# A change to a kernel

A Trainium2 kernel in raw Bass. Each change is traced through the code before it is run; then its result is given, and at the end why.

## The inputs

From the reference program:

~~~python
D_MODEL = 1024
BATCH = 1
SEQ = 1024
DEPTH = 1
N_ATTN_HEADS = 8
HEAD_DIM = 64
ATTN_WIDTH = N_ATTN_HEADS * HEAD_DIM
CONV_GROUPS = 8
CONV_WIDTH = 512
CONV_K = 3
D_FF = 4 * D_MODEL
PLE_DIM = 256
Q_BLOCK = 128
EPS = 1e-6
SPLIT_SIZES = (ATTN_WIDTH, ATTN_WIDTH, ATTN_WIDTH, CONV_WIDTH, CONV_WIDTH, CONV_WIDTH, D_MODEL, D_MODEL)
SPLIT_POINTS = tuple(int(v) for v in np.cumsum(SPLIT_SIZES)[:-1])
D_IN = sum(SPLIT_SIZES)
DEPTH_2 = 2
N_MEM = 256
BLOCK_Q = 128
MIX_WIDTH = D_MODEL
MEM_WIDTH = D_MODEL // 4
MAIN_WIDTH = MIX_WIDTH - MEM_WIDTH
MEM_HEADS = 4
MEM_DIM = MEM_WIDTH // MEM_HEADS
MLA_V = 64
MLA_HEADS = MAIN_WIDTH // MLA_V
MLA_NOPE = 64
MLA_ROPE = 32
MLA_QK = MLA_NOPE + MLA_ROPE
Q_LORA = 384
KV_LORA = 256
ROPE_THETA = 10000.0
MAX_POS_OFFSET = 4096
FOX_DIM = 64
FOX_HEADS = MAIN_WIDTH // FOX_DIM
N_A = (DEPTH_2 + 1) // 2
N_B = DEPTH_2 // 2
A_IN = Q_LORA + KV_LORA + MLA_ROPE + MEM_WIDTH + MIX_WIDTH
_drawn_inputs = setup_inputs
def setup_inputs(seed=0):
    out = dict(first_inputs(seed))
    for name, value in second_inputs(seed + 1).items():
        if name != "x":
            out[name + "_2"] = value
    return out
def setup_inputs(seed=0):
    import zlib
    import numpy as np
    out = dict(_drawn_inputs(seed))
    spreads = {}
    factors = {'g_ple': 8.0,
     'norm_pre_2': 5.145,
     'norm_post_2': 7.744,
     'mem_norm_2': 8.0,
     'q_norm_a_2': 8.0,
     'kv_norm_a_2': 8.0}
    for name, (base, spread) in spreads.items():
        noise = np.random.default_rng([zlib.crc32(name.encode()), seed]).standard_normal(out[name].shape)
        drawn = base * np.exp(spread * noise) if base else spread * noise
        out[name] = __import__('jax').numpy.asarray(drawn.astype(out[name].dtype))
    for name, factor in factors.items():
        out[name] = (out[name] * factor).astype(out[name].dtype)
    return out
~~~

## The kernel

This version passes the check below. Parts that the changes do not touch are left out, as marked.

~~~python
from contextlib import ExitStack
import numpy as np
import concourse.bass as bass
from concourse import mybir
F32 = mybir.dt.float32
F32R = mybir.dt.float32r
I32 = mybir.dt.int32
ALU = mybir.AluOpType
ACT = mybir.ActivationFunctionType
AX = mybir.AxisListType
P = 128
S = 1024
D = 1024
KT = D // P
HALF = 512
N_MEM = 256
EPS = 1e-6
SB_PAIRS = 4
CONV_TILES = 4
FF = 4 * D
FF_CHUNK = 256
MLA_HEADS = 12
FOX_PAIRS = 6
# ... lines 24 to 32 left out
C_INV, C_OFF, C_SIGN, C_SHIFT = 1548, 1549, 1550, 1551
# ... lines 34 to 36 left out
V_PRE2, V_POST2, V_MEM = 40, 56, 72
# ... lines 38 to 46 left out
TOTAL_SLABS = sum(N_SLABS.values())
class Tally:
# ... lines 49 to 52 left out
    def take(self, what, k=1):
        before = self.now(what)
        self.counts[what if isinstance(what, str) else id(what)] = before + k
        return before
    def next(self, what, k=1):
        return self.take(what, k) + k
def program(nc, wall, vecs, consts, xt, pt, memt, pos, spill_x, spill_o, spill_out, spill_gate, out):
# ... lines 60 to 73 left out
    wh = sb("wh", [P, 2, KT, P], F32R)
    wl = sb("wl", [P, 2, KT, P], F32R)
    with nc.sbuf_tensor("xold_t", [P, KT, S], F32) as xold_t, nc.sbuf_tensor("z_t", [P, KT, S], F32) as z_t:
# ... lines 77 to 81 left out
    hh = sb("hh", [P, KT, S], F32R)
    hl = sb("hl", [P, KT, S], F32R)
# ... lines 84 to 94 left out
    gate_t = z_t
# ... lines 96 to 147 left out
    trig = at(18, "trig", [P, S], F32)
    qf = at(19, "qf", [P, S], F32)
    ang = [at(26, "ang0", [P, S], F32), at(19, "ang1", [P, S], F32), at(18, "ang2", [P, S], F32)]
# ... lines 151 to 156 left out
    y_h, y_l = at(0, "y_h", [P, KT, S], F32R), at(8, "y_l", [P, KT, S], F32R)
    gt, gt_late = ([at(u + i, f"gt{u + i}", [P, S], F32) for i in range(2)] for u in (1, 16))
    go = [at(22 + i, f"go{i}", [P, S], F32) for i in range(4)]
    ps = ctx.enter_context(nc.psum_tensor("ps", [P, 2, S], F32))
# ... lines 161 to 163 left out
    init_in, p_in, m_in, pos_in, xold_in = map(sem, ("init_in", "p_in", "m_in", "pos_in", "xold_in"))
    x_in = [sem(f"x_in{k}") for k in range(KT)]
    raw_in, out_in = [sem(f"raw_in{i}") for i in range(2)], [sem(f"out_in{i}") for i in range(4)]
    ot_out, spill_done, end_out = map(sem, ("ot_out", "spill_done", "end_out"))
    w_high, w_split, slab_begun, work_done = map(sem, ("w_high", "w_split", "slab_begun", "work_done"))
    work_free = [sem(f"work_free{i}") for i in range(2)]
    act_end, dve_end, act_chain, dve_chain = map(sem, ("act_end", "dve_end", "act_chain", "dve_chain"))
    const_ready = sem("const_ready")
    high_ready, tile_ready, tile_split = map(sem, ("high_ready", "tile_ready", "tile_split"))
    sq_ready, sq_used, rt_ready, diag_ready = map(sem, ("sq_ready", "sq_used", "rt_ready", "diag_ready"))
    nt_ready, nh_ready, norm_ready = map(sem, ("nt_ready", "nh_ready", "norm_ready"))
    upd_ready, final_ready = map(sem, ("upd_ready", "final_ready"))
# ... lines 176 to 183 left out
    table_ready, sin_ready, qn_ready, rope_ready = map(sem, ("table_ready", "sin_ready", "qn_ready", "rope_ready"))
    row_done = sem("row_done")
    ahead_ready, fox_ready = map(sem, ("ahead_ready", "fox_ready"))
    gate_out, gate_in = [sem(f"gate_out{i}") for i in range(2)], sem("gate_in")
    silu_ready = sem("silu_ready")
# ... lines 189 to 195 left out
    for pair in range(SB_PAIRS):
# ... lines 197 to 205 left out
        pair, u = divmod(step, NU // SB_PAIRS)
# ... lines 207 to 214 left out
    def attention_steps(heads, pieces):
        table, group = pieces
        steps = []
        for n in range(4 * heads + 1):
            h, c = divmod(n, 4)
            following = h // group + 1
            if group == heads:
                piece = table.get(n)
            else:
                piece = table.get((h % group, c)) if following * group < heads else None
# ... lines 225 to 231 stand in the diff
        return [(0, min(keys, HALF))] + ([(HALF, keys)] if keys > HALF else [])
    @block.sync
    def _(sp):
        sp.dma_start(con[:], consts).then_inc(init_in, 16)
        sp.dma_start(vec[:], vecs).then_inc(init_in, 16)
# ... lines 237 to 247 left out
        for k in range(KT):
            sp.wait_ge(final_ready, k + 1)
# ... lines 250 to 252 left out
    def _(pool):
        def split(s, slab_words):
            loaded, begun, high = slab_words
            pool.wait_ge(raw_in[s], loaded)
            if begun is not None:
                pool.wait_ge(slab_begun, begun)
            pool.tensor_tensor(wh[:, s, :, :], raw[:, s, :, :], ones.unsqueeze(1).broadcast_to([P, KT, P]), ALU.mult).then_inc(w_high, 1)
            pool.wait_ge(w_high, high)
            pool.tensor_tensor(wl[:, s, :, :], raw[:, s, :, :], wh[:, s, :, :].bitcast(F32), ALU.subtract).then_inc(w_split, 1)
# ... lines 262 to 266 left out
        if TOTAL_SLABS % 2:
            last = TOTAL_SLABS - 1
            split(0, (8 * last + 16, last, last + 1))
    @block.tensor
    def _(pe):
        t = Tally()
        def work():
            w = t.take("work")
            if w >= 2:
                pe.wait_ge(work_free[w % 2], w // 2)
            return w, w % 2
        def evacuated(w):
            pe.wait_ge(work_free[w % 2], w // 2 + 1)
        def slab():
            s = t.take("slab")
            pe.wait_ge(w_split, s + 1)
            t.fresh = True
            return s % 2
        def proj(w, sl, ks, rh, rl, n=S, ready=None):
            halves = [(a, min(a + HALF, n)) for a in range(0, n, HALF)]
            for i, k in enumerate(ks):
                if ready:
                    ready(i)
                for j, (lw, r) in enumerate(((wh, rh), (wh, rl), (wl, rh))):
                    for a, b in halves:
                        m = pe.matmul(ps[:, w, a:b], lw[:, sl, k, :], r[:, i, a:b],
                                      start=(i == 0 and j == 0), stop=(i == len(ks) - 1 and j == 2))
                        if t.fresh:
                            m.then_inc(slab_begun, 1)
                            t.fresh = False
            m.then_inc(work_done, 1)
        def product(ks, rh, rl, n=S, ready=None, sl=None):
            sl = slab() if sl is None else sl
# ... lines 300 to 305 stand in the diff
                m = pe.transpose(ps[:, slot, j * P:(j + 1) * P], src[:, j * P:(j + 1) * P], ident)
            m.then_inc(work_done, 1)
            return w
        def square_sums(k, ktiles, n, bank=0):
            pe.wait_ge(sq_ready, t.next(sq_ready))
            if k == 0:
                pe.matmul(ob[:, bank, 0:8], zero_r[:, :].bitcast(F32), ones[:, 0:8], start=True, stop=True, skip_group_check=True)
            at_slot = t.take("sq") % 2
            for j in range(n // P):
                m = pe.matmul(ob[:, bank, j:j + 1], sq[at_slot][:, j * P:(j + 1) * P], ones[:, 0:1],
                              start=False, stop=True, skip_group_check=True)
            m.then_inc(sq_used, 1)
        def norm_row(n):
            pe.wait_ge(diag_ready, t.next(diag_ready))
            for a in range(0, n, HALF):
                b = min(a + HALF, n)
                m = pe.matmul(row[:, a:b], ones, diag[:, a:b], start=True, stop=True)
            m.then_inc(row_done, 1)
# ... lines 324 to 333 left out
        def norm_tiles(ktiles):
            base = t.take(norm_ready, ktiles)
            return lambda i: pe.wait_ge(norm_ready, base + i + 1)
        pe.wait_ge(init_in, 32)
        pe.wait_ge(const_ready, 1)
        norm_stats(KT, S)
        ready = norm_tiles(KT)
        def sb_project(piece, pair):
            if piece == "vt":
# ... lines 343 to 349 stand in the diff
                return
            if a == 0:
                if number > 0:
                    pe.wait_ge(piece_free, number)
                if piece != "vt":
                    t.sb_slab = slab()
            for k in range(a, b):
# ... lines 357 to 359 left out
                for j, (lw, r) in enumerate(((wh, hh), (wh, hl), (wl, hh))):
                    for c in range(0, S, HALF):
                        m = pe.matmul(ps[:, PIECE_SLOT, c:c + HALF], lw[:, t.sb_slab, k, :], r[:, k, c:c + HALF],
                                      start=(k == 0 and j == 0), stop=(k == KT - 1 and j == 2))
                        if t.fresh:
                            m.then_inc(slab_begun, 1)
# ... lines 366 to 392 left out
        def av(u):
            pair, chunk, kb, first, n = SB_UNITS[u]
            pe.wait_ge(pwl_ready, u + 1)
            if first_of_chunk(u):
                if t.now("chunks") > 0:
                    pe.wait_ge(o_ready, t.now("chunks"))
                t.take("chunks")
                if chunk == 0 and pair > 0:
                    pe.wait_ge(piece_free, 4 * pair)
                clear(ob)
            v = vs[pair % 2]
            for h in range(2):
                for a, r in ((0, pw_h), (1, pw_h), (0, pw_l[u % 3])):
# ... lines 406 to 412 stand in the diff
        logits(0)
        clear(aux)
        for step in range(NU + 3):
            if step >= 3:
# ... lines 417 to 435 left out
        for m in range(KT):
# ... lines 437 to 439 left out
            product(range(4), o_h, o_l, sl=sl, ready=(lambda i: pe.wait_ge(o_in, 32)) if m == 0 else None)
# ... lines 441 to 443 left out
        def from_split(ktiles):
            base = t.take(tile_split, ktiles)
            return lambda i: pe.wait_ge(tile_split, base + i + 1)
        ready = from_split(KT)
        with_sums(lambda m: product(range(KT), hh, hl, ready=ready if m == 0 else None))
        norm_row(S)
        norm_stats(KT, S)
# ... lines 451 to 460 stand in the diff
                    sl = slab()
                    for m in range(4):
                        product([2 * m, 2 * m + 1], f_h[(c - 1) % 2], f_l[(c - 1) % 2], sl=sl,
                                ready=(lambda i: pe.wait_ge(tile_split, b + i + 1)) if q == m == 0 else None)
                        if c == nch and 4 * q + m >= 2:
                            square_sums(4 * q + m - 2, KT, S)
        for m in range(KT - 2, KT):
            square_sums(m, KT, S)
        norm_row(S)
        norm_stats(KT, S)
        nready = norm_tiles(KT)
        ready = from_split(2)
        for q in range(2):
            sl = slab()
# ... lines 475 to 485 stand in the diff
        for layer in range(2):
            for j in range(2):
                product(range(KT), m_h, m_l, n=N_MEM, ready=ready)
                ready = None
            for j in range(2):
                w = product(range(KT), m_h, m_l, n=N_MEM)
                evacuated(w)
                transposes(mv, 2)
        norm_row(S)
        ready = norm_tiles(KT)
        def attend(heads, pieces, project, q_of, k_of, v_of, rows, keys_of, causal, bias=None):
            def scores(n, qi):
# ... lines 498 to 504 left out
                if bias:
                    if qi == 0:
                        pe.wait_ge(ahead_ready, t.next(ahead_ready))
# ... lines 508 to 516 left out
                m.then_inc(work_done, 1)
            def turn(n, j):
                if j == 0:
                    pe.wait_ge(pn_ready, t.next(pn_ready, 2))
# ... lines 521 to 530 left out
            def values(n, g, j):
# ... lines 532 to 537 left out
                last = j == keys_of(c) // 256 - 1
# ... lines 539 to 546 left out
            for now, before, piece, following in attention_steps(heads, pieces):
# ... lines 548 to 559 left out
                for j in range(groups):
                    values(before, turned[j], j)
                    if j + 2 < groups:
                        turned.append(turn(before, j + 2))
        def memory_attention(layer, ready):
            product_pair(ready)
            attend(4, MEMORY[layer], lambda piece, group: product(range(KT), hh, hl),
# ... lines 567 to 607 stand in the diff
            if piece == "q":
                state["slab"] = slab()
                product(range(3), cq_h, cq_l, sl=state["slab"], ready=readyq if h == 0 else None)
            elif piece == "kv":
                state["kv"] = product(range(3, 5), ckv_h, ckv_l, sl=state["slab"], ready=readykv if h == 0 else None)
            else:
                evacuated(state["kv"])
                transposes(kvf, 8)
        for piece in ("q", "kv", "vt"):
# ... lines 617 to 622 left out
        ready = norm_tiles(KT)
        memory_attention(1, ready)
        product(range(KT), hh, hl)
        def fox_piece(piece, pair):
            if piece == "vt":
                evacuated(state["v"])
                transposes(fvt, 8)
            else:
                state[piece] = product(range(KT), hh, hl)
        for piece in ("q", "k", "v", "vt"):
            fox_piece(piece, 0)
# ... lines 634 to 639 stand in the diff
    ccol = lambda c, rows=slice(0, P): con[rows, c:c + 1]
    LO, HI = slice(0, 64), slice(64, P)
    @block.scalar
    def _(act):
        t = Tally()
        def work():
            w = t.take("work")
            act.wait_ge(work_done, w + 1)
            return w, w % 2
        def skip(n=1):
            t.take("work", n)
        def evacuated(w):
            act.wait_ge(work_free[w % 2], w // 2 + 1)
        def chain(ins):
            ins.then_inc(act_chain, 1)
            act.wait_ge(act_chain, t.next(act_chain))
        def copy(out_, in_, scale=1.0):
            return act.activation(out_, in_, ACT.Copy, scale=scale)
        def take_out(dst, func=ACT.Copy, n=S, **kw):
            w, slot = work()
            act.activation(dst, ps[:, slot, 0:n], func, **kw).then_inc(work_free[slot], 1)
            return w
# ... lines 662 to 666 left out
        def roots(n, d, bank=0, after=0):
            act.wait_ge(sq_used, t.now(sq_used) - after)
            act.activation(rt[bank][:, 0:n // P], ob[:, bank, 0:n // P], ACT.Sqrt, bias=ccol(C_EPS), scale=1.0 / d).then_inc(rt_ready, 1)
        def norm_stats(src, ktiles, n, d, ready=None):
# ... lines 671 to 675 left out
        def take_out_with_square(dst):
            w, slot = work()
            square(ps[:, slot, :])
            copy(dst, ps[:, slot, :]).then_inc(work_free[slot], 1)
        def norm_tiles(ktiles, n, dst):
            for k in range(ktiles):
                act.wait_ge(nt_ready, t.next(nt_ready))
                copy(dst[:, k, :], nt[k % 2][:, 0:n]).then_inc(nh_ready, 1)
        def updated():
            base = t.take(upd_ready, KT)
            return lambda i: act.wait_ge(upd_ready, base + i + 1)
        def q_pair(q):
            w, slot = work()
            copy(q[LO, 0, :], ps[LO, slot, :], SCALE_64)
            copy(q[HI, 1, :], ps[HI, slot, :], SCALE_64).then_inc(high_ready, 1)
# ... lines 691 to 694 left out
        def sb_take(piece, pair, slot, free):
            if piece == "q":
                q = pads[pair % 2][0]
                copy(q[LO, 0, :], ps[LO, slot, :], SCALE_64)
                copy(q[HI, 1, :], ps[HI, slot, :], SCALE_64).then_inc(high_ready, 1)
            elif piece == "k":
                copy(ks[pair % 2][0][:, :], ps[:, slot, :]).then_inc(high_ready, 1)
            elif piece == "v":
                copy(vts[pair % 2][:, :], ps[:, slot, :]).then_inc(free, 1)
            else:
                copy(vs[pair % 2][0][:, :, :], ps[:, slot, :].rearrange("p (k f) -> p k f", k=8)).then_inc(high_ready, 1)
        for piece in ("q", "k", "v", "vt"):
            w, slot = work()
            sb_take(piece, 0, slot, work_free[slot])
        for step in range(NU + 4):
# ... lines 710 to 725 left out
            if 0 <= m < NU:
# ... lines 727 to 730 left out
                copy(sp_h[m % 2][:, :, 0:nm_], eb[m % 3][:, :, 0:nm_]).then_inc(sph_ready, 1)
            if 0 <= b < NU:
# ... lines 733 to 735 left out
                copy(pw_h[:, :, 0:SB_UNITS[b][4]], zb_n).then_inc(pwh_ready, 1)
            if a < NU:
                act.wait_ge(ea_ready, a + 1)
                act.activation(e, e, ACT.Ln, bias=ccol(C_ONE), scale=1.0).then_inc(ln_ready, 1)
            done = step - 3
            if 0 <= done < NU and SB_UNITS[done][2] == 0:
# ... lines 742 to 747 left out
                copy(op_h[HI, cols], ob[0:64, 1, :]).then_inc(oh_ready, 1)
# ... lines 749 to 766 left out
        base = t.take(tile_ready, KT)
        for m in range(KT):
            if base + m > 0:
                act.wait_ge(tile_ready, base + m)
# ... lines 771 to 773 left out
        act.wait_ge(work_done, t.now("work"))
        act.wait_ge(tile_ready, base + KT)
        act.dma_start(x_t[:, :, :], xt.rearrange("(k p) s -> p k s", p=P)).then_inc(xold_in, 16)
        for k in range(KT):
            copy(hh[:, k, :], mix_t[:, k, :]).then_inc(high_ready, 1)
# ... lines 779 to 783 left out
        nch = FF // FF_CHUNK
        for c in range(nch + 1):
            if c < nch:
                for j in range(2):
                    take_out(fr[:, :], ACT.Relu)
                    act.wait_ge(tile_ready, t.next(tile_ready))
                    copy(f_h[c % 2][:, j, :], ff[:, :]).then_inc(high_ready, 1)
# ... lines 791 to 806 left out
        for k in range(2):
            copy(p_h[:, k, :], p_t[:, k, :]).then_inc(high_ready, 1)
        for m in range(KT):
            take_out(y_t[:, m, :])
        base = t.take(tile_ready, KT)
        for m in range(KT):
            if m > 0:
                act.wait_ge(tile_ready, base + m)
                square(x_t[:, m - 1, :])
            take_out(pg[:, :], ACT.Sigmoid)
        act.wait_ge(tile_ready, base + KT)
        square(x_t[:, KT - 1, :])
        spilled = [0]
        def spill():
            act.dma_start(spill_x, x_t[:, :, :]).then_inc(spill_done, 16)
# ... lines 822 to 828 left out
        for layer in range(2):
            for j in range(2):
                w, slot = work()
                copy(km_h[layer][:, j, :], ps[:, slot, 0:N_MEM]).then_inc(high_ready, 1)
            for j in range(2):
                take_out(mv[:, :], n=N_MEM)
                w, slot = work()
                copy(vm_h[layer][:, :, j * P:(j + 1) * P], ps[:, slot, 0:N_MEM].rearrange("p (k f) -> p k f", k=2)).then_inc(high_ready, 1)
# ... lines 837 to 839 left out
        def attend(heads, pieces, project, keys_of, tile_of):
            def turned():
                g = t.take("pt")
                act.wait_ge(pt_done, g + 1)
                copy(pt_h[g % 2][:, :], aux[:, g % 2, :]).then_inc(pth_ready, 1)
            for now, before, piece, following in attention_steps(heads, pieces):
                groups = keys_of(before % 4) // 256 if before is not None else 0
                for i in range(2):
                    if i < groups:
                        turned()
                    if now is not None:
# ... lines 851 to 853 left out
                        act.wait_ge(nm_ready, t.next(nm_ready))
                        act.activation(prob[now % 2][i][:, 0:keys], ps[:, w % 2, 0:keys], ACT.Exp, bias=nm[:, j:j + 1],
                                       scale=1.0, accum_out=rsum[:, j:j + 1]).then_inc(work_free[w % 2], 1)
# ... lines 857 to 860 left out
                if before is not None:
# ... lines 862 to 868 left out
                    copy(ot[rows, c * 256:(c + 1) * 256], ob[0:64, o % 2, 0:256]).then_inc(oa_taken, 1)
# ... lines 870 to 884 left out
        def gate_to_dram(m, tiles=gt):
            i = t.take("gates")
            if i >= 2:
                act.wait_ge(gate_out[i % 2], 16 * (i // 2))
            w = take_out(tiles[i % 2][:, :])
            evacuated(w)
            act.dma_start(spill_gate[m], tiles[i % 2][:, :]).then_inc(gate_out[i % 2], 16)
        def gates_from_dram():
# ... lines 893 to 899 stand in the diff
            def fetch(m):
# ... lines 901 to 917 stand in the diff
        act.wait_ge(spill_done, spilled[0])
        barrier(act, t, act_end)
# ... lines 920 to 940 stand in the diff
            last = copy(high[96:P, :], qf[64:96, :])
        last.then_inc(high_ready, 1)
        gates_from_dram()
        def latent_piece(piece, h):
            if piece == "q":
                w, slot = work()
                copy(qf[LO, :], ps[LO, slot, :], SCALE_MLA).then_inc(qn_ready, 1)
                act.wait_ge(rope_ready, t.next(rope_ready))
                copy(qa[h % 2][0][:, :], qf[:, :]).then_inc(high_ready, 1)
            elif piece == "kv":
                w, slot = work()
                chain(copy(kvf[:, :], ps[:, slot, :]))
                copy(ka[h % 2][0][LO, :], kvf[LO, :]).then_inc(high_ready, 1)
            else:
                w, slot = work()
                copy(va[h % 2][0][:, :, :], ps[:, slot, :].rearrange("p (k f) -> p k f", k=8)[:, :, 64:P]).then_inc(high_ready, 1)
# ... lines 957 to 963 stand in the diff
        norm_tiles(KT, S, hh)
        barrier(act, t, act_end)
        act.wait_ge(spill_done, spilled[0])
        memory_attention(1)
        w, slot = work()
        act.preload_act_table_set("natural_log_exp_and_others")
        act.activation(fx[:, :], ps[:, slot, :], ACT.Identity, bias=vcol(V_BF)).then_inc(work_free[slot], 1)
# ... lines 971 to 973 left out
        act.activation(fe[:, :], fe[:, :], ACT.Ln, bias=ccol(C_ONE), scale=1.0).then_inc(ln_ready, 1)
        def fox_piece(piece, pair):
            if piece == "q":
                q_pair(pads[pair % 2][0])
            elif piece == "k":
                w, slot = work()
                copy(kf[pair % 2][0][:, :], ps[:, slot, :]).then_inc(high_ready, 1)
            elif piece == "v":
                take_out(fvt[:, :])
# ... lines 983 to 995 stand in the diff
        def work():
            w = t.take("work")
            dve.wait_ge(work_done, w + 1)
            return w, w % 2
        def skip(n=1):
            t.take("work", n)
        def evacuated(w):
            dve.wait_ge(work_free[w % 2], w // 2 + 1)
# ... lines 1004 to 1006 left out
        def chain(ins):
            dve.wait_ge(dve_chain, link(ins))
        def low(dst, src, hi):
            return dve.tensor_tensor(dst, src, hi.bitcast(F32), ALU.subtract)
        def low_out(dst, hi, slot_src, slot):
            dve.wait_ge(high_ready, t.next(high_ready))
            low(dst, slot_src, hi).then_inc(work_free[slot], 1)
        def norm_row(n, bank=0):
            dve.wait_ge(rt_ready, t.next(rt_ready))
            chain(dve.reciprocal(rs[:, 0:n // P], rt[bank][:, 0:n // P]))
            for j in range(n // P):
                i = dve.tensor_scalar(diag[:, j * P:(j + 1) * P], ident, rs[:, j:j + 1], None, ALU.mult)
            i.then_inc(diag_ready, 1)
            dve.wait_ge(row_done, t.next(row_done))
        def norm_tiles(src, ktiles, n, gain, hi, lo):
            base = t.take(norm_ready, ktiles)
            for k in range(ktiles + 1):
                if k < ktiles:
                    if k >= 2:
                        dve.wait_ge(norm_ready, base + k - 1)
                    dve.scalar_tensor_tensor(out=nt[k % 2][:, 0:n], in0=src[:, k, :], scalar=vcol(gain + k),
                                                 in1=row[:, 0:n], op0=ALU.mult, op1=ALU.mult).then_inc(nt_ready, 1)
                if k > 0:
                    dve.wait_ge(nh_ready, t.next(nh_ready))
                    low(lo[:, k - 1, :], nt[(k - 1) % 2][:, 0:n], hi[:, k - 1, :]).then_inc(norm_ready, 1)
        def norm(src, ktiles, n, gain, hi, lo, bank=0):
            norm_row(n, bank)
            norm_tiles(src, ktiles, n, gain, hi, lo)
        def update(ysrc, xsrc, dst, gain, ready=upd_ready):
# ... lines 1036 to 1050 left out
        def q_pair(q_high, q_low):
            w, slot = work()
            dve.wait_ge(high_ready, t.next(high_ready))
# ... lines 1054 to 1056 left out
            i.then_inc(work_free[slot], 1)
# ... lines 1058 to 1064 left out
        def sb_take(piece, pair, slot, free):
            if piece == "v":
                return
            dve.wait_ge(high_ready, t.next(high_ready))
# ... lines 1069 to 1079 left out
        for piece in ("q", "k", "v", "vt"):
            w, slot = work()
            sb_take(piece, 0, slot, work_free[slot])
        for step in range(NU + 4):
# ... lines 1084 to 1124 left out
            if 0 <= done < NU and SB_UNITS[done][2] == 0:
# ... lines 1126 to 1129 left out
                low(op_l[HI, cols], ob[0:64, 1, :], op_h[HI, cols]).then_inc(o_ready, 1)
# ... lines 1131 to 1135 left out
        for j in range(CONV_TILES):
# ... lines 1137 to 1139 left out
            dve.tensor_tensor(cu[:, 2:2 + S], ps[:, slot, :], cc[:, :], ALU.mult).then_inc(work_free[slot], 1)
# ... lines 1141 to 1148 left out
            dve.tensor_tensor(cv[:, :], cv[:, :], ps[:, slot, :], ALU.mult).then_inc(work_free[slot], 1)
            dve.wait_ge(high_ready, t.next(high_ready))
            low(c_l[:, j, :], cv[:, :], c_h[:, j, :]).then_inc(tile_split, 1)
        for m in range(KT):
# ... lines 1153 to 1155 left out
            dve.tensor_tensor(ga[:, :], ps[:, slot, :], ga[:, :], ALU.mult).then_inc(work_free[slot], 1)
            w2, slot = work()
            evacuated(wc)
            dve.tensor_tensor(gc[:, :], ps[:, slot, :], gc[:, :], ALU.mult).then_inc(work_free[slot], 1)
            evacuated(w)
            evacuated(w2)
            dve.tensor_tensor(mix_t[:, m, :], ga[:, :], gc[:, :], ALU.add).then_inc(tile_ready, 1)
        for k in range(KT):
            dve.wait_ge(high_ready, t.next(high_ready))
            low(hl[:, k, :], mix_t[:, k, :], hh[:, k, :]).then_inc(tile_split, 1)
        skip(KT)
        dve.wait_ge(xold_in, 16)
        update(y_t, x_t, x_t, V_POST)
        norm(x_t, KT, S, V_MLP, hh, hl)
        nch = FF // FF_CHUNK
        t.take(tile_split, CONV_TILES + KT)
        for c in range(nch + 1):
            if c < nch:
                for j in range(2):
# ... lines 1175 to 1178 left out
                    dve.tensor_tensor(ff[:, :], fr[:, :], fr[:, :], ALU.mult).then_inc(tile_ready, 1)
                    dve.wait_ge(high_ready, t.next(high_ready))
# ... lines 1181 to 1184 left out
            elif c > 1:
                for m in range(KT):
                    w, slot = work()
                    dve.tensor_tensor(y_t[:, m, :], y_t[:, m, :], ps[:, slot, :], ALU.add).then_inc(work_free[slot], 1)
# ... lines 1189 to 1191 left out
        for k in range(2):
            dve.wait_ge(high_ready, t.next(high_ready))
            low(p_l[:, k, :], p_t[:, k, :], p_h[:, k, :]).then_inc(tile_split, 1)
        skip(KT)
        for m in range(KT):
# ... lines 1197 to 1199 left out
            dve.tensor_tensor(x_t[:, m, :], x_t[:, m, :], pg[:, :], ALU.add).then_inc(tile_ready, 1)
# ... lines 1201 to 1213 left out
        def attend(heads, pieces, project, keys_of, forget=False):
# ... lines 1215 to 1219 left out
            def normed(n, qi, w):
# ... lines 1221 to 1224 left out
                dve.tensor_scalar(p, p, rinv[:, i:i + 1], None, ALU.mult).then_inc(pn_ready, 1)
            def turned():
                g = t.take("pt")
                dve.wait_ge(pth_ready, t.next(pth_ready))
                low(pt_l[g % 2][:, :], aux[:, g % 2, :], pt_h[g % 2][:, :]).then_inc(ptl_ready, 1)
            def forget_terms(n):
                h, c = divmod(n, 4)
                dve.tensor_scalar(a_head[:, c * 256:(c + 1) * 256], a_base[:, c * 256:(c + 1) * 256], ccol(C_HEAD + h),
                                  None, ALU.mult).then_inc(ahead_ready, 1)
# ... lines 1234 to 1250 left out
                if piece:
                    project(piece, following)
                    for _ in range(2, groups):
                        turned()
        def memory_attention(layer):
# ... lines 1256 to 1267 stand in the diff
                low(y_l[:, m, :], g, y_h[:, m, :]).then_inc(tile_split, 1)
            skip(KT)
            dve.wait_ge(xold_in, 32 if gain == V_POST2 else 48)
            update(z_t, xold_t, x_t, gain, ready)
        def rope(slot, dst):
            chain(dve.tensor_tensor(dst[64:96, :], ps[64:96, slot, :], trig[64:96, :], ALU.mult))
            chain(dve.tensor_tensor(ps[64:96, slot, :], ps[96:P, slot, :], trig[96:P, :], ALU.mult))
            return dve.tensor_tensor(dst[64:96, :], ps[64:96, slot, :], dst[64:96, :], ALU.add)
# ... lines 1276 to 1288 left out
        c1 = 6.28125
        c2 = float(np.float32(np.round((turn - c1) * 2 ** 21) / 2 ** 21))
        c3 = float(np.float32(turn - c1 - c2))
        for c in (c1, c2, c3):
            chain(dve.scalar_tensor_tensor(out=a1, in0=a2, scalar=-c, in1=a1, op0=ALU.mult, op1=ALU.add))
# ... lines 1294 to 1307 stand in the diff
        dve.wait_ge(high_ready, t.next(high_ready))
        for high, rest in ((ka_h, ka_l), (ka2_h, ka2_l)):
            low(rest[64:96, :], qf[64:96, :], high[64:96, :])
            last = low(rest[96:P, :], qf[64:96, :], high[64:96, :])
        chain(last)
        def latent_piece(piece, h):
            if piece == "q":
                w, slot = work()
                dve.wait_ge(qn_ready, t.next(qn_ready))
                dve.tensor_tensor(qf[HI, :], ps[HI, slot, :], trig[HI, :], ALU.mult).then_inc(rope_ready, 1)
                dve.wait_ge(high_ready, t.next(high_ready))
                low(qa[h % 2][1][:, :], qf[:, :], qa[h % 2][0][:, :]).then_inc(work_free[slot], 1)
            elif piece == "kv":
                w, slot = work()
                low_out(ka[h % 2][1][LO, :], ka[h % 2][0][LO, :], kvf[LO, :], slot)
            else:
                w, slot = work()
                low_out(va[h % 2][1][:, :, :], va[h % 2][0][:, :, :],
                        ps[:, slot, :].rearrange("p (k f) -> p k f", k=8)[:, :, 64:P], slot)
# ... lines 1327 to 1340 stand in the diff
        chain(dve.tensor_tensor_scan(out=fx[:, :], data0=fone[:, :], data1=fe[:, :], initial=0.0, op0=ALU.mult, op1=ALU.add))
        chain(dve.tensor_copy(b_all[:, :], fx[:, :]))
        chain(dve.tensor_copy(a_base[0:32, :], b_all[0:32, :].bitcast(F32)))
        chain(dve.tensor_tensor(a_base[32:64, :], fx[32:64, :], b_all[32:64, :].bitcast(F32), ALU.subtract))
        chain(dve.memset(a_base[HI, :], -1.0))
        chain(dve.tensor_tensor(b_all[96:P, :], fx[96:P, :], b_all[96:P, :].bitcast(F32), ALU.subtract))
        dve.memset(b_all[LO, :].bitcast(F32), 1.0).then_inc(fox_ready, 1)
        def fox_piece(piece, pair):
# ... lines 1349 to 1353 left out
            elif piece == "v":
                skip()
            else:
                w, slot = work()
                low_out(vf[pair % 2][1][:, :, :], vf[pair % 2][0][:, :, :],
                        ps[:, slot, :].rearrange("p (k f) -> p k f", k=8), slot)
# ... lines 1360 to 1366 stand in the diff
    return w.reshape(k, P, m, P).transpose(2, 1, 0, 3)
def padded(w, cols):
    full = np.zeros((w.shape[0], P), np.float32)
    for at, a, b in cols:
        full[:, at:at + b - a] = w[:, a:b]
    return full
def weight_stream(w_in, w_attn_out, w_conv_out, w_o, w_up, w_down, w_ple_gate, w_ple_proj, w_mem_kv,
                  w_out, w_in_a, w_q_up_a, w_kv_up_a, w_in_b):
    slabs = []
    win = tiles_of(w_in)
    for pair in range(SB_PAIRS):
# ... lines 1378 to 1385 left out
    for c in range(FF // FF_CHUNK + 1):
        if c < FF // FF_CHUNK:
            slabs += [up[2 * c], up[2 * c + 1]]
        if c > 0:
            down = tiles_of(w_down[(c - 1) * FF_CHUNK:c * FF_CHUNK])
            slabs += [np.concatenate(down[4 * q:4 * q + 4], 1) for q in range(2)]
    pp = tiles_of(w_ple_proj)
    slabs += [np.concatenate(pp[4 * q:4 * q + 4], 1) for q in range(2)]
    slabs += list(tiles_of(w_ple_gate))
# ... lines 1395 to 1413 stand in the diff
    v = np.zeros((P, N_VEC), np.float32)
    for at, g in gains:
        v[:, at:at + g.size // P] = g.reshape(-1, P).T
    v[:, V_BGA:V_BGA + 16] = b_gate.reshape(16, P).T
    v[:, V_CONV:V_CONV + 12] = w_conv.reshape(12, P).T
# ... lines 1419 to 1424 left out
    before = i[:, None] < i[None, :]
# ... lines 1426 to 1444 left out
def kernel(**inputs):
# ... lines 1446 to 1463 left out
    args = [nc.dram_tensor(n, v.shape, mybir.dt.from_np(v.dtype), kind="ExternalInput").ap() for n, v in arrays.items()]
    args.append(nc.dram_tensor("spill_x", [P, KT, S], F32).ap())
    args.append(nc.dram_tensor("spill_o", [SB_PAIRS, P, 2, S], F32).ap())
    args.append(nc.dram_tensor("spill_out", [KT, P, S], F32).ap())
    args.append(nc.dram_tensor("spill_gate", [KT, P, S], F32).ap())
    args.append(nc.dram_tensor("out_t", [D, S], F32, kind="ExternalOutput").ap())
# ... lines 1470 to 1472 left out
~~~

## The check

Each version is built for the chip and then run in the instruction-level simulator with its race detector on. The run must end, and the outputs must be finite and agree with the reference within bounds. A version can fail by a data race, a semaphore race, a deadlock, NaN or inf, wrong values, a read of memory that it has not written, or a refusal by the build. The simulator fills memory that was never written with NaN and refuses most reads of bytes that still belong to an earlier tile.

## Change 1, to the kernel above

~~~diff
--- before.py
+++ after.py
@@ -225,7 +225,7 @@
             steps.append((n if n < 4 * heads else None, n - 1 if n > 0 else None, piece, following))
         return steps
     MEMORY = ({i + 2: piece for i, piece in enumerate(["cq0", "cq1", "cq2", "ckv0", "ckv1"] + [f"gate{m}" for m in range(5)])}, 4), \
-             ({i + 2: f"gate{i}" for i in range(KT)}, 4)
+             ({}, 4)
     LATENT = ({(0, 0): "q", (0, 1): "kv", (0, 2): "vt"}, 1)
     FOX = ({(0, 0): "q", (0, 1): "k", (1, 0): "v", (1, 1): "vt"}, 2)
     def widths(keys):
@@ -300,6 +300,24 @@
             w, slot = work()
             proj(slot, sl, ks, rh, rl, n, ready)
             return w
+        def product_pair(ready):
+            sls, slots = [], []
+            for k in range(KT):
+                if ready:
+                    ready(k)
+                for i in range(2):
+                    if k == 0:
+                        sls.append(slab())
+                        slots.append(work()[1])
+                    for j, (lw, r) in enumerate(((wh, hh), (wh, hl), (wl, hh))):
+                        for a in range(0, S, HALF):
+                            m = pe.matmul(ps[:, slots[i], a:a + HALF], lw[:, sls[i], k, :], r[:, k, a:a + HALF],
+                                          start=(k == 0 and j == 0), stop=(k == KT - 1 and j == 2))
+                            if j == a == 0 and k == (0, KT - 1)[i]:
+                                m.then_inc(slab_begun, 1)
+                    if k == KT - 1:
+                        m.then_inc(work_done, 1)
+            t.fresh = False
         def transposes(src, n):
             w, slot = work()
             for j in range(n):
@@ -343,7 +361,7 @@
                 evacuated(t.now("work") - 1)
                 transposes(vts[pair % 2], 8)
             else:
-                product(range(KT), hh, hl, ready=ready if piece == "q" else None)
+                product(range(KT), hh, hl)
         def sb_part(step):
             piece, a, b, pair, number = sb_piece(step)
             if not piece:
@@ -406,7 +424,8 @@
                     m = pe.matmul(ob[0:64, h, first:first + n], v[a][:, kb, h * 64:(h + 1) * 64], r[:, h, 0:n],
                                   start=False, stop=True, skip_group_check=True)
             m.then_inc(av_done, 1)
-        for piece in ("q", "k", "v", "vt"):
+        product_pair(ready)
+        for piece in ("v", "vt"):
             sb_project(piece, 0)
         for w in (t.now("work") - 2, t.now("work") - 1):
             evacuated(w)
@@ -451,10 +470,11 @@
         ready = norm_tiles(KT)
         nch = FF // FF_CHUNK
         for c in range(nch + 1):
-            if c < nch:
+            if c == 0:
+                product_pair(ready)
+            elif c < nch:
                 for j in range(2):
-                    product(range(KT), hh, hl, ready=ready)
-                    ready = None
+                    product(range(KT), hh, hl)
             if c > 0:
                 b = t.take(tile_split, 2)
                 for q in range(2):
@@ -475,11 +495,11 @@
             for m in range(4):
                 product([2 * m, 2 * m + 1], p_h, p_l, sl=sl, ready=ready)
                 ready = None
-        for m in range(KT):
-            product(range(KT), hh, hl, ready=nready)
-            nready = None
-            if m > 0:
-                square_sums(m - 1, KT, S, 1)
+        product_pair(nready)
+        for m in range(1, KT):
+            if m > 1:
+                product(range(KT), hh, hl)
+            square_sums(m - 1, KT, S, 1)
         square_sums(KT - 1, KT, S, 1)
         norm_stats(KT, N_MEM)
         ready = norm_tiles(KT)
@@ -567,41 +587,25 @@
                    lambda h: [q[:, h % 2, :] for q in pads[h // 2]], lambda h: (km_h[layer][:, h // 2, :], km_l[layer][:, h // 2, :]),
                    lambda h, kb: (vm_h[layer][:, kb, h * 64:h * 64 + 64], vm_l[layer][:, kb, h * 64:h * 64 + 64]),
                    P, lambda c: N_MEM, False)
-        def product_pair(ready):
-            sls, slots = [], []
-            for k in range(KT):
-                if ready:
-                    ready(k)
-                for i in range(2):
-                    if k == 0:
-                        sls.append(slab())
-                        slots.append(work()[1])
-                    for j, (lw, r) in enumerate(((wh, hh), (wh, hl), (wl, hh))):
-                        for a in range(0, S, HALF):
-                            m = pe.matmul(ps[:, slots[i], a:a + HALF], lw[:, sls[i], k, :], r[:, k, a:a + HALF],
-                                          start=(k == 0 and j == 0), stop=(k == KT - 1 and j == 2))
-                            if j == a == 0 and k == (0, KT - 1)[i]:
-                                m.then_inc(slab_begun, 1)
-                    if k == KT - 1:
-                        m.then_inc(work_done, 1)
-            t.fresh = False
+        def gates():
+            for m in range(KT):
+                product(range(KT), hh, hl)
         def output():
             ready = from_split(KT)
             with_sums(lambda m: product(range(KT), y_h, y_l, ready=ready if m == 0 else None))
             norm_row(S)
         memory_attention(0, ready)
-        for m in range(5, KT):
-            product(range(KT), hh, hl)
-            if m == 5:
-                for k in range(3):
-                    square_sums(k, 3, S, 0)
-                for k in range(2):
-                    square_sums(k, 2, S, 1)
-                norm_row(S)
-                readyq = norm_tiles(3)
-            elif m == 6:
-                norm_row(S)
-                readykv = norm_tiles(2)
+        product(range(KT), hh, hl)
+        for k in range(3):
+            square_sums(k, 3, S, 0)
+        for k in range(2):
+            square_sums(k, 2, S, 1)
+        product(range(KT), hh, hl)
+        norm_row(S)
+        readyq = norm_tiles(3)
+        product(range(KT), hh, hl)
+        norm_row(S)
+        readykv = norm_tiles(2)
         product(range(KT), hh, hl)
         state = {}
         def latent_piece(piece, h):
@@ -634,6 +638,7 @@
         attend(2 * FOX_PAIRS, FOX, fox_piece, lambda h: [q[:, h % 2, :] for q in pads[h // 2 % 2]], lambda h: kf[h // 2 % 2],
                lambda h, kb: [v[:, kb, h % 2 * 64:h % 2 * 64 + 64] for v in vf[h // 2 % 2]],
                P, lambda c: (c + 1) * 256, True, (a_head, b_all))
+        gates()
         output()
         assert t.now("slab") == TOTAL_SLABS, (t.now("slab"), TOTAL_SLABS)
     vcol = lambda c, rows=slice(0, P): vec[rows, c:c + 1]
@@ -893,7 +898,7 @@
             for i in range(2):
                 act.wait_ge(gate_out[i], 8 * t.now("gates"))
             act.dma_start(gate_t[:, :, :], spill_gate.rearrange("k p s -> p k s")).then_inc(gate_in, 16)
-        def gates_and_output():
+        def gates_and_output(gates_here):
             barrier(act, t, act_end)
             act.wait_ge(ot_out, t.now(ot_out))
             base, n_out = t.take(tile_ready, KT), t.take(out_in, KT) // 4
@@ -901,17 +906,33 @@
                 act.dma_start(go[m % 4][:, :], spill_out[m]).then_inc(out_in[m % 4], 16)
             for m in range(4):
                 fetch(m)
-            act.wait_ge(spill_done, spilled[0])
-            act.dma_start(xold_t[:, :, :], spill_x).then_inc(xold_in, 16)
-            act.wait_ge(gate_in, 16 * (n_out // 2 + 1))
-            for m in range(KT + 1):
-                if m < KT:
-                    act.activation(gate_t[:, m, :], gate_t[:, m, :], ACT.Silu).then_inc(silu_ready, 1)
-                if m > 0:
-                    act.wait_ge(tile_ready, base + m)
-                    if m + 3 < KT:
-                        fetch(m + 3)
-                    copy(y_h[:, m - 1, :], gate_t[:, m - 1, :]).then_inc(high_ready, 1)
+            def residual():
+                act.wait_ge(spill_done, spilled[0])
+                act.dma_start(xold_t[:, :, :], spill_x).then_inc(xold_in, 16)
+            if gates_here:
+                for m in range(KT):
+                    if m > 0:
+                        act.wait_ge(tile_ready, base + m)
+                    last = take_out(gt_late[m % 2][:, :], ACT.Silu)
+                    if m > 0:
+                        copy(y_h[:, m - 1, :], gt_late[(m - 1) % 2][:, :]).then_inc(high_ready, 1)
+                        if m + 3 < KT:
+                            fetch(m + 3)
+                act.wait_ge(tile_ready, base + KT)
+                copy(y_h[:, KT - 1, :], gt_late[(KT - 1) % 2][:, :]).then_inc(high_ready, 1)
+                act.wait_ge(work_done, last + 1)
+                residual()
+            else:
+                residual()
+                act.wait_ge(gate_in, 16)
+                for m in range(KT + 1):
+                    if m < KT:
+                        act.activation(gate_t[:, m, :], gate_t[:, m, :], ACT.Silu).then_inc(silu_ready, 1)
+                    if m > 0:
+                        act.wait_ge(tile_ready, base + m)
+                        if m + 3 < KT:
+                            fetch(m + 3)
+                        copy(y_h[:, m - 1, :], gate_t[:, m - 1, :]).then_inc(high_ready, 1)
             for m in range(KT):
                 take_out_with_square(z_t[:, m, :])
             roots(S, D)
@@ -920,21 +941,22 @@
         memory_attention(0)
         barrier(act, t, act_end)
         act.dma_start(posi[HI, :], pos.partition_broadcast(64)).then_inc(pos_in, 16)
-        gate_to_dram(5, gt_late)
         for k in range(3):
+            if k == 2:
+                gate_to_dram(5, gt_late)
             square(cq_t[:, k, :])
         roots(S, 384, 0)
         for k in range(2):
             square(ckv_t[:, k, :])
         roots(S, 256, 1)
+        act.wait_ge(table_ready, 1)
+        act.activation(trig[HI, :], ang[1][HI, :], ACT.Sin).then_inc(sin_ready, 1)
+        skip()
         act.wait_ge(gate_out[0], 16 * 3)
         norm_tiles(3, S, cq_h)
         gate_to_dram(6, gt_late)
         norm_tiles(2, S, ckv_h)
         gate_to_dram(7, gt_late)
-        skip()
-        act.wait_ge(table_ready, 1)
-        act.activation(trig[HI, :], ang[1][HI, :], ACT.Sin).then_inc(sin_ready, 1)
         barrier(act, t, act_end)
         for high in (ka_h, ka2_h):
             copy(high[64:96, :], qf[64:96, :])
@@ -957,7 +979,7 @@
         for piece in ("q", "kv", "vt"):
             latent_piece(piece, 0)
         attend(MLA_HEADS, LATENT, latent_piece, lambda c: (c + 1) * 256, lambda pair: pair)
-        gates_and_output()
+        gates_and_output(False)
         ready = updated()
         norm_stats(x_t, KT, S, D, ready)
         spill()
@@ -983,13 +1005,11 @@
             else:
                 w, slot = work()
                 copy(vf[pair % 2][0][:, :, :], ps[:, slot, :].rearrange("p (k f) -> p k f", k=8)).then_inc(high_ready, 1)
-                if pair == FOX_PAIRS - 1:
-                    gates_from_dram()
         act.wait_ge(fox_ready, 1)
         for piece in ("q", "k", "v", "vt"):
             fox_piece(piece, 0)
         attend(2 * FOX_PAIRS, FOX, fox_piece, lambda c: (c + 1) * 256, lambda pair: pair)
-        gates_and_output()
+        gates_and_output(True)
     @block.vector
     def _(dve):
         t = Tally()
@@ -1256,12 +1276,17 @@
             q_pair(*pads[0])
             q_pair(*pads[1])
             attend(4, MEMORY[layer], lambda piece, group: skip(), lambda c: N_MEM)
-        def gates_and_output(gain, ready):
+        def gates_and_output(gain, ready, gates_here):
             barrier(dve, t, dve_end)
             n_out = t.take("out_use", KT) // 4
             for m in range(KT):
-                g = gate_t[:, m, :]
-                dve.wait_ge(silu_ready, t.next(silu_ready))
+                if gates_here:
+                    w = t.take("work")
+                    evacuated(w)
+                    g = gt_late[m % 2][:, :]
+                else:
+                    g = gate_t[:, m, :]
+                    dve.wait_ge(silu_ready, m + 1)
                 dve.wait_ge(out_in[m % 4], 16 * (n_out + m // 4 + 1))
                 dve.tensor_tensor(g, g, go[m % 4][:, :], ALU.mult).then_inc(tile_ready, 1)
                 dve.wait_ge(high_ready, t.next(high_ready))
@@ -1294,14 +1319,14 @@
         chain(dve.tensor_scalar(a1, a1, ccol(C_SHIFT, HI), None, ALU.add))
         dve.tensor_scalar(a1, a1, 3.1415925, -3.1415925, ALU.min, ALU.max).then_inc(table_ready, 1)
         skip()
+        w, slot = work()
         norm(cq_t, 3, S, V_QN, cq_h, cq_l)
+        dve.wait_ge(sin_ready, t.next(sin_ready))
+        chain(dve.tensor_scalar(trig[96:P, :], trig[96:P, :], ccol(C_SIGN, slice(96, P)), None, ALU.mult))
+        rope(slot, qf).then_inc(work_free[slot], 1)
         skip()
         norm(ckv_t, 2, S, V_KVN, ckv_h, ckv_l, 1)
         skip()
-        dve.wait_ge(sin_ready, t.next(sin_ready))
-        chain(dve.tensor_scalar(trig[96:P, :], trig[96:P, :], ccol(C_SIGN, slice(96, P)), None, ALU.mult))
-        w, slot = work()
-        rope(slot, qf).then_inc(work_free[slot], 1)
         evacuated(w)
         dve.tensor_scalar(trig[HI, :], trig[HI, :], SCALE_MLA, None, ALU.mult)
         barrier(dve, t, dve_end)
@@ -1327,14 +1352,14 @@
         for piece in ("q", "kv", "vt"):
             latent_piece(piece, 0)
         attend(MLA_HEADS, LATENT, latent_piece, lambda c: (c + 1) * 256)
-        gates_and_output(V_POST2, upd_ready)
+        gates_and_output(V_POST2, upd_ready, False)
         norm(x_t, KT, S, V_PRE2 + 8, hh, hl)
         barrier(dve, t, dve_end)
         zero_pads(pads[0] + pads[1])
         memory_attention(1)
         w = t.take("work")
         for i in range(2):
-            dve.wait_ge(gate_out[i], 16 * KT)
+            dve.wait_ge(gate_out[i], 16 * KT // 2)
         chain(dve.memset(fone[:, :], 1.0))
         dve.wait_ge(ln_ready, NU + 1)
         chain(dve.scalar_tensor_tensor(out=fe[:, :], in0=fx[:, :], scalar=0.0, in1=fe[:, :], op0=ALU.min, op1=ALU.subtract))
@@ -1360,7 +1385,7 @@
         for piece in ("q", "k", "v", "vt"):
             fox_piece(piece, 0)
         attend(2 * FOX_PAIRS, FOX, fox_piece, lambda c: (c + 1) * 256, forget=True)
-        gates_and_output(V_POST2 + 8, final_ready)
+        gates_and_output(V_POST2 + 8, final_ready, True)
     ctx.close()
 def tiles_of(w):
     k, m = w.shape[0] // P, w.shape[1] // P
@@ -1395,19 +1420,20 @@
     for layer in range(2):
         slabs += list(tiles_of(w_mem_kv[layer]))
     slabs += list(tiles_of(w_in_a[:, 672:928])) + list(tiles_of(w_in_a[:, 0:640]))
-    slabs += list(tiles_of(w_in_a[:, 928:1952]))
+    slabs += list(tiles_of(w_in_a[:, 928:1696]))
     slabs += list(tiles_of(padded(w_in_a, [(64, 640, 672), (96, 656, 672), (112, 640, 656)])))
+    slabs += list(tiles_of(w_in_a[:, 1696:1952]))
     for h in range(MLA_HEADS):
         q = tiles_of(padded(w_q_up_a, [(0, 96 * h, 96 * h + 96), (96, 96 * h + 80, 96 * h + 96), (112, 96 * h + 64, 96 * h + 80)]))[0]
         kv = tiles_of(w_kv_up_a[:, P * h:P * (h + 1)])[0]
         slabs.append(np.concatenate([q, kv, np.zeros((P, 3, P), np.float32)], 1))
     slabs += list(tiles_of(w_out[0]))
-    slabs += list(tiles_of(w_in_b[:, 2316:2572])) + list(tiles_of(w_in_b[:, 2572:3596]))
+    slabs += list(tiles_of(w_in_b[:, 2316:2572]))
     slabs += list(tiles_of(padded(w_in_b, [(32 * q, 2304, 2316) for q in range(4)])))
     qkv = tiles_of(w_in_b[:, 0:2304])
     for pair in range(FOX_PAIRS):
         slabs += [qkv[6 * i + pair] for i in range(3)]
-    slabs += list(tiles_of(w_out[1]))
+    slabs += list(tiles_of(w_in_b[:, 2572:3596])) + list(tiles_of(w_out[1]))
     assert len(slabs) == TOTAL_SLABS
     return np.ascontiguousarray(np.stack(slabs))
 def vectors(gains, b_gate, w_conv, b_f):
~~~

### Trace

1. Hunks in order.
 - `MEMORY[1]` becomes `({}, 4)`.
 - `product_pair` moves up; it now serves the first q and k, the first MLP pair and the first two PLE gates.
 - PE regroups gate 5, the rope key (kr), gate 6 and gate 7, and adds `gates()` after the FOX attention.
 - ACT `gates_and_output(gates_here)` gets a branch on `gt_late`, `go`, `y_h`, `tile_ready`, `high_ready`, `xold_in`.
 - ACT moves gate 5 after two squares and the Sin before the norms.
 - The `gates_from_dram()` call in `fox_piece` goes.
 - DVE `gates_and_output` reads `gt_late`; `rope` moves between the two norms; the `gate_out` wait becomes `16 * KT // 2`.
 - Host slab order changes.

2. `product_pair` and the weight ring. Pool splits slab `last` on `slab_begun >= last`, so slab s needs slab s-1 begun, meaning slab s-2 is finished. In a pair A, B, A signals at `k == 0`, which lets B be split, and PE then waits for B in `slab()`. B signals at k=7, i=1, after A's last matmul (i=0, k=7). The Trainium skill states that matmuls start and complete in program order, so A's slot is free when A+2 is split. `t.fresh = False` afterwards is only a guard against a third signal: the next product here takes its own `slab()`, which sets the flag again. No cycle.

3. PSUM in the pair. At k=0, `work()` is taken twice, each waiting on the slot's previous `work_free`. Accumulation runs from `start` at k=0, j=0 to `stop` at k=7, j=2, per bank of 512 columns, and the two slots occupy different banks. `work_done` rises for i=0, then i=1, the order in which ACT and DVE count q, k or the two up tiles.

4. PLE. Does the loop keep count? Pair gives works 0 and 1; m=1 does only `square_sums(0)`; m=2 does product then sums(1); m=7 product, sums(6), then sums(7) after. Eight products and eight sums. ACT at m=1 squares tile 0 and takes work 1; nothing waits backwards. MLP: c=0 pair, 0<c<nch two products, c=nch none, as before.

5. Slab order, layer 0. PE consumes two memory queries, five latents, gates 0 to 4, then gate 5, kr, gate 6, gate 7. Host: 928:1696 is 768 columns, six gates, then the padded kr, then 1696:1952, two gates. Match. Layer 1: two queries, the forget slab, qkv, then eight gates and `w_out[1]`; PE runs `product_pair`, `product`, FOX, `gates()`, `output()`. Match, total unchanged.

6. Work counts in the regrouped part, gate 5 as w. DVE: `skip()`, `work()` (w+1), `skip()`, `skip()`. ACT: gate 5, `skip()`, gate 6, gate 7. They agree with PE.

7. Could the regrouping deadlock? ACT squares two tiles and takes gate 5; the third square may need sums(0), which PE issues after gate 5. PE then finishes the sums and runs kr before `norm_row(S)`. DVE waits for kr, then for roots, then diag; PE's row follows. DVE's cq norm needs ACT `norm_tiles(3)`, preceded by the Sin, whose `table_ready` DVE raised before all this. Rope needs only `sin_ready` and kr. Gate 6 needs gate 5 freed; gate 7 needs rope's `work_free`, which does not depend on PE's second row. No cycle.

8. Data around rope. `ang1` and `qf` share unit 19. The Sin reads `ang[1][HI, :]`, and DVE writes `qf[64:96]` only after `sin_ready`. The last `trig` scaling follows `evacuated(w)`, so rope has finished with it. The second row matmul waits for diag of the second norm, issued behind DVE's reads of `row`; the skill gives DVE as strict FIFO.

9. DRAM gates. Indices 0 to 7 leave four per parity, 64 each: `8 * t.now("gates")` is 64 and `16 * KT // 2` is 64. The old 128 would have hung; the new value meets the count. `silu_ready` is now used for one layer, so `m + 1` matches 1 to 8, and `gate_in` 16 is one load.

10. New branch, ring `gt_late`. m=0: ACT writes slot 0; DVE `evacuated(w)` sees it, multiplies, raises base+1. m=1: ACT waits base+1, writes slot 1, copies `y_h[0]`. DVE makes `y_l[0]`, then multiplies tile 1 and raises base+2. m=2: ACT waits base+2 before overwriting slot 0. Is `low` of tile 0 finished? It precedes the multiply of tile 1 on FIFO DVE, so yes. m=7 is the same; then base+8 and the last copy. `high_ready` is eight on each side.

11. `fetch(m + 3)` at m=1 to 4 loads tiles 4 to 7 into `go[0..3]`; at m=1, slot 0 was consumed by tile 0's multiply, proved by base+1. DVE waits `out_in[m % 4]` with n_out = 2, reaching 3 and 4 times 16.

12. Are hh and hl intact for the late gates? `xold_t` and `z_t` sit in a closed `with` before `hh` and `hl`, which suggests aliasing; the lines between are left out. If aliased, the old load of `gate_t` would destroy `hl`; that call is removed, and `residual()` runs after `work_done >= last + 1`, all gate matmuls done. `z_t` is first written by output evacuations, later still. The last FOX pair already read hh and hl, and no printed line rewrites them before `gates()`.

13. `gt_late` at units 16 and 17 against FOX leftovers: the first ACT write follows `barrier(act, t, act_end)`, the `ot_out` wait and the gate's `work_done`, which PE raises after all FOX matmuls. y_h (0-7), y_l (8-15), go (22-25) do not overlap it. The barrier body is left out.

14. DVE takes eight works then `skip(KT)`; ACT takes eight then eight. `xold_in` still reaches 48. With `MEMORY[1]` empty, `table.get(n)` is None on all three engines.

15. Forecast: no fault found. The riskiest new access is ACT's reuse of `gt_late[m % 2]` and the reload of `xold_t`; they are closed by `act.wait_ge(tile_ready, base + m)` and `act.wait_ge(work_done, last + 1)`. The remainder of doubt is in the left-out barrier and arena lines.

Verdict before the run: it passes the check (chance of passing: 85 in 100).

### Result

The version passed the check.

## Why change 1 passed

A near version failed with a data race:

~~~text
RaceCondition: Single-core race (core 0)
WRITE(gt16) without proper synchronization with prior op READ(gt16) which is DVE instruction #2094, but this WRITE is only synchronized with DVE instructions through #2093.
Prior Instruction I-25374 : DVE TensorTensor wait:S[high_ready]>=134 out=[dt.float32r@y_l_set:[[8192, 128], [1, 1024]]] in=[dt.float32@gt16_set:[[1024, 128], [1, 1024]], dt.float32@y_h_set:[[8192, 128], [1, 1024]]] op=AluOpType.subtract  update:S[tile_split]++1
[cut]
~~~

From that version to this one:

~~~diff
--- before.py
+++ after.py
@@ -912,7 +912,8 @@
             if gates_here:
                 for m in range(KT):
+                    if m > 0:
+                        act.wait_ge(tile_ready, base + m)
                     last = take_out(gt_late[m % 2][:, :], ACT.Silu)
                     if m > 0:
-                        act.wait_ge(tile_ready, base + m)
                         copy(y_h[:, m - 1, :], gt_late[(m - 1) % 2][:, :]).then_inc(high_ready, 1)
                         if m + 3 < KT:
~~~

The tightest new access is the two-slot ring `gt_late`. DVE uses each gate tile twice: the multiply, which raises `tile_ready`, and then `low(y_l[:, m, :], g, y_h[:, m, :])`, which raises `tile_split`. A slot may be rewritten only after that second read.

In this version ACT at trip m runs `act.wait_ge(tile_ready, base + m)` before `take_out(gt_late[m % 2][:, :], ACT.Silu)`. That value is raised by the multiply of tile m-1, which stands on DVE behind the `low` of tile m-2, the last reader of the slot. The Trainium skill gives VectorE as a strict FIFO. No cycle forms: that `low` needs only the `y_h` copy of tile m-2, which ACT made one trip earlier.

The near version put the wait after `take_out`. Its trip m had then seen only `base + m - 1`, the multiply of tile m-2. The message says so: DVE is synchronized through #2093, while the read of `gt16` is #2094, a subtract into `y_l`. #2093 is likely the multiply just ahead of it, and the writer, which the printed part does not name, likely ACT's `take_out` into slot 0.

The rule comes from the code and the message: a signal from the multiply does not cover a later read of the same tile.

The trace in hindsight. The forecast was right. Step 10 decided it: it asked whether `low` of tile 0 was finished before slot 0 is overwritten at m=2, and closed it with base+2 and DVE order; the near version's race is that access. The counts hold on recount: 64 per parity in step 9, the 48 and 64 waits on `out_in` in step 11, 768 columns for six gates in step 5. Step 12's aliasing of `hh` and `hl` under `xold_t` and `z_t` was inferred from left-out lines, and step 13 leaned on an unprinted barrier body. The pass settles both doubts for the simulator; not run on a chip.

To carry over. When a change evacuates into a two-slot ring whose tile another engine reads twice, check that the wait before the overwrite covers the last read and not only the operation that raises the semaphore. Here that meant waiting for the next tile's multiply before `take_out`, rather than after it.
